# A change to a kernel

A Trainium2 kernel in Tile for eight cores. Each change is traced through the code before it is run; then its result is given, and at the end why.

## The inputs

From the reference program:

~~~python
D_MODEL = 2048
BATCH = 1
SEQ = 256
DEPTH = 2
GRID_W = 64
CTX_LEN = 256
GLA_HEADS = 4
GLA_DK = 256
GLA_DV = 256
GLA_KEY_W = GLA_HEADS * GLA_DK
GLA_VAL_W = GLA_HEADS * GLA_DV
GLA_GATE_RANK = 16
GLA_TAU = 16.0
GLA_CHUNK = 64
CONV_W = D_MODEL // 2
CONV_K = 3
POOL_W = D_MODEL
POOL_WINDOWS = (2, 4, 8, 16)
POOL_GROUP = POOL_W // len(POOL_WINDOWS)
E_SIZES = (GLA_KEY_W, GLA_VAL_W, GLA_GATE_RANK, GLA_GATE_RANK, GLA_KEY_W, GLA_VAL_W,
           CONV_W, CONV_W, CONV_W, CONV_W)
E_IN = sum(E_SIZES)
E_STATE_COLS = GLA_KEY_W + GLA_VAL_W + 2 * GLA_GATE_RANK
E_MIX = GLA_VAL_W + CONV_W
O_IN = 2 * POOL_W
LN_EPS = 1e-5
kernel_name = 'hybrid_gla_shortconv_pool_deepnorm_prefix'
_drawn_inputs = setup_float32
def setup_float32(seed: int = 0) -> dict:
    key = jax.random.key(0)
    ks = jax.random.split(key, 20)
    ne = (DEPTH + 1) // 2
    no = DEPTH // 2
    beta = (8.0 * DEPTH) ** -0.25
    def nrm(k, shape, s):
        return jax.random.normal(k, shape, jnp.float32) * s
    return {
        'x': nrm(ks[0], (BATCH, SEQ, D_MODEL), 1.0),
        'c': nrm(ks[1], (BATCH, D_MODEL), 1.0),
        'ctx': nrm(ks[2], (BATCH, CTX_LEN, D_MODEL), 1.0),
        'c_ctx': nrm(ks[3], (D_MODEL,), 1.0),
        'w_ada': nrm(ks[4], (DEPTH, D_MODEL, 3 * D_MODEL), 0.5 * D_MODEL ** -0.5),
        'b_ada': nrm(ks[5], (DEPTH, 3 * D_MODEL), 0.02),
        'ln_g': 1.0 + nrm(ks[6], (DEPTH, D_MODEL), 0.02),
        'ln_b': nrm(ks[7], (DEPTH, D_MODEL), 0.02),
        'w_in_e': nrm(ks[8], (ne, D_MODEL, E_IN), D_MODEL ** -0.5),
        'w_gate_f': nrm(ks[9], (ne, GLA_GATE_RANK, GLA_KEY_W), GLA_GATE_RANK ** -0.5),
        'b_gate_f': nrm(ks[10], (ne, GLA_KEY_W), 0.1),
        'w_gate_b': nrm(ks[11], (ne, GLA_GATE_RANK, GLA_KEY_W), GLA_GATE_RANK ** -0.5),
        'b_gate_b': nrm(ks[12], (ne, GLA_KEY_W), 0.1),
        'gla_norm_w': 1.0 + nrm(ks[13], (ne, GLA_DV), 0.02),
        'conv_w': nrm(ks[14], (ne, CONV_K, CONV_W), CONV_K ** -0.5),
        'w_out_e': nrm(ks[15], (ne, E_MIX, D_MODEL), beta * E_MIX ** -0.5),
        'w_in_o': nrm(ks[16], (no, D_MODEL, O_IN), D_MODEL ** -0.5),
        'w_pool': nrm(ks[17], (no, len(POOL_WINDOWS), POOL_GROUP, POOL_GROUP), POOL_GROUP ** -0.5),
        'pool_scale': 1.0 + nrm(ks[18], (no, POOL_W), 0.02),
        'w_out_o': nrm(ks[19], (no, POOL_W, D_MODEL), beta * POOL_W ** -0.5),
    }
def setup_float32(seed=0):
    import zlib
    import numpy as np
    out = dict(_drawn_inputs(seed))
    spreads = {}
    factors = {'ctx': 6.51,
     'c_ctx': 8.0,
     'b_ada': 6.833,
     'w_gate_f': 8.0,
     'b_gate_f': 8.0,
     'w_gate_b': 8.0,
     'b_gate_b': 8.0,
     'gla_norm_w': 48.163,
     'pool_scale': 49.293}
    for name, (base, spread) in spreads.items():
        noise = np.random.default_rng([zlib.crc32(name.encode()), seed]).standard_normal(out[name].shape)
        drawn = base * np.exp(spread * noise) if base else spread * noise
        out[name] = jnp.asarray(drawn.astype(out[name].dtype))
    for name, factor in factors.items():
        out[name] = (out[name] * factor).astype(out[name].dtype)
    return out
def setup_inputs():
    return {k: jnp.asarray(v).astype(jnp.bfloat16) for k, v in setup_float32(0).items()}
~~~

## The kernel

This version passes the check below. Parts that the changes do not touch are left out, as marked.

~~~python
import numpy as np
import ml_dtypes
from concourse import mybir
import concourse.bass as bass
from concourse.libnrt import PhysicalAddress, get_dma_mask_from_physical, logical_to_physical_core_id
BF = mybir.dt.bfloat16
F32 = mybir.dt.float32
ACT = mybir.ActivationFunctionType
ALU = mybir.AluOpType
AX = mybir.AxisListType
D = 2048
L = 256
KT = 16
EPS = 1e-5
ALPHA = 4.0 ** 0.25
SMALL = (1, 2, 4, 8, 16)
BIG = (32, 64, 128)
WINDOWS = (2, 4, 8, 16)
def input_shard_spec():
    every = ("core_a", "core_b", "hbm")
    return {
        "x": (None, None, every),
# ... lines 23 to 61 left out
def phys_of(arm, rank):
    base = arm.logical - arm.logical % 8
    return logical_to_physical_core_id(base + rank, arm.node_id_4)
# ... lines 65 to 68 left out
def arrivals(arm, rank):
    return bin(get_dma_mask_from_physical(phys_of(arm, rank), arm.pa.phys)).count("1")
def kernel(tc, ins, outs):
# ... lines 72 to 77 left out
    mg_d = nc.inline_tensor(mg_np, name="pool_mix_table")
    inv_d = nc.inline_tensor(inv_np, name="pool_count_table")
    PE, DVE, POOL, SP, SC = (mybir.EngineType.PE, mybir.EngineType.DVE, mybir.EngineType.Pool, mybir.EngineType.SP,
                             mybir.EngineType.Activation)
    sp = nc.sync.partition_id()
    with tc.sbuf_pool(name="sbuf", bufs=1) as pool, tc.psum_pool(name="psum", bufs=1) as ps, tc.manual_schedule():
        def sb(shape, dt, name, **kw):
            return pool.tile(shape, dt, name=name, **kw)
        def bank(name, i):
            return ps.tile([128, 512], F32, name=name, tag=f"bank{i}")
        def bankb(name, i):
            return ps.tile([128, 1024], BF, name=name, tag=f"bank{i}")
        mm = nc.tensor.matmul
        def warm(n):
            if n:
                w = bank("warm", 7)
                for _ in range(n):
                    mm(w[:], lhsT=wrm[:, 0:128], rhs=wrm[:], start=True, stop=True)
        tt_ = nc.vector.tensor_tensor
# ... lines 97 to 100 left out
        AB = sb([128, 2, 4, 256], BF, "AB")
        QG = sb([128, 2, 256], BF, "QG")
        CD = sb([128, 2, 2, 256], BF, "CD")
        ya_all = sb([128, 8, 256], BF, "ya_all")
        yb_all = sb([128, 8, 256], BF, "yb_all")
        o_recv = sb([128, 512], BF, "o_recv")
        mod1 = sb([128, 8, 4], F32, "mod1")
        t_all = [sb([128, 8, 256], BF, f"t_all{j}") for j in range(2)]
# ... lines 109 to 116 left out
        UX, UX1, UC, SAX, SAC, SB, SCD, SYA, SO, SYB, SM1, ST0, ST1, SST1, SZ, SZ0, SZ1, SSA, SSB, SGA, SGB = range(21)
        with tc.collective(replica_groups=group, shared_outs=shared, sems=21) as cc:
            S = cc.sems
            incs = {}
            def bcast(i, dst, src, pat):
                incs[i] = (cc.remote_dma_broadcast_einops(dst, src, remote_sem=S[i], repeat=pat), dst)
            def arrive(i):
                cc.wait_inc(S[i], incs[i][0], acquire=[incs[i][1]])
            def swap(sends, waits):
                for arm in tc.SwitchCoreId([POOL], n=128):
                    r = arm.logical % 8
                    for i, dst, src in sends:
                        cc.remote_dma(dst(r % 2), src(r % 2), remote_sem=S[i], **send_args(arm, r ^ 1))
                    for i, dst, *n in waits:
                        cc.wait_inc(S[i], arrivals(arm, r ^ 1) * (n[0] if n else 1), acquire=[dst(r % 2)])
            DEP = mybir.DependencyInfo(mybir.DependencyClass.Sync, mybir.DependencyReason.DATA)
            big = []
            def ld(out, in_, after=None, eng=None):
                i = (eng or nc.sync).dma_start(out=out, in_=in_)
                if after is not None:
                    for a in (after if isinstance(after, (list, tuple)) else [after]):
                        tc.add_manual_dep(i.ins, a.ins.name, DEP, reason="pace")
                return i
            def ldw(out, in_, after=None):
                deps = [big[-2]] if len(big) >= 2 else []
                if after is not None:
                    deps.append(after)
                big.append(ld(out, in_, after=deps))
# ... lines 145 to 147 left out
            ident = sb([128, 128], BF, "ident")
# ... lines 149 to 152 left out
            wB = sb([128, KT, 256], BF, "wB", tag="w8b")
            def halves(dst, src, after=None):
                v = src.rearrange("(k p) n -> p k n", p=128)
                for hh in range(2):
                    ldw(dst[:, 8 * hh:8 * hh + 8, :], v[:, 8 * hh:8 * hh + 8, :], after=after)
                    after = None
# ... lines 159 to 170 left out
            wv0 = [ins["w_ada"][0, :, bass.ds(a * D + sp * 256, 256)].rearrange("(k p) n -> p k n", p=128) for a in range(2)]
            def ld_ada(a, hh):
                big.append(ld(wada0[:, a, 8 * hh:8 * hh + 8, :], wv0[a][:, 8 * hh:8 * hh + 8, :]))
            wie = ins["w_in_e"][0]
# ... lines 175 to 201 left out
            ones_f = sb([128, 256], F32, "ones_f")
# ... lines 203 to 210 left out
            ident_f = sb([128, 128], F32, "ident_f")
# ... lines 212 to 242 left out
            cols = sb([128, 40], F32, "cols")
# ... lines 244 to 248 left out
            wBv = wie[:, bass.ds(2080 + par * 1024 + hd * 256, 256)].rearrange("(k p) n -> p k n", p=128)
            for hh in range(2):
                big.append(ld(wB[:, 8 * hh:8 * hh + 8, :], wBv[:, 8 * hh:8 * hh + 8, :], after=xev))
            bcast(UC, uTc[:], uo[1][:], "R p j f -> S p R j f")
            masks = sb([128, 11, 64], BF, "masks")
            ld(masks[:], mask_d[:], after=uev)
            wCD = sb([128, 2, KT, 256], BF, "wCD", tag="w16a")
            halves(wCD[:, 0], wie[:, bass.ds(5152 - par * 1024 + hd * 256, 256)])
            halves(wCD[:, 1], wie[:, bass.ds(6176 + par * 1024 + hd * 256, 256)])
            nla = [sb([128, 2, 256], F32, f"nla{v}") for v in range(2)]
            rT = [sb([64, 256], BF, f"rT{v}") for v in range(2)]
            gx = sb([128, 514], F32, "gx")
# ... lines 261 to 265 left out
            pend = []
            def fill(n):
                for _ in range(min(n, len(pend))):
                    f = pend.pop(0)
                    f()
            def ux(v, k):
                return uTx[k % 2][:, k // 2, :] if v == 0 else uTc[:, k // 2, k % 2, :]
            KORD = list(range(0, KT, 2)) + list(range(1, KT, 2))
# ... lines 274 to 280 left out
            def evac_r(v, aps):
                for t in range(2):
                    nc.vector.tensor_copy(out=rtk[v][:, t, 0:32], in_=aps[t][:, 256:288])
                    tt_(out=rtk[v][:, t, 32:64], in0=aps[t][:, 256:288], in1=rtk[v][:, t, 0:32], op=ALU.subtract)
            def evac_ab(v, aps):
                for t in range(2):
                    nc.scalar.copy(AB[:, bass.ds(acp, 1), 2 * v + t, :], aps[t][:, 0:256].unsqueeze(1))
            def gate_r(v):
                rp = bankb("rp", 1)
                for t in range(2):
                    nc.tensor.transpose(rp[0:64, 128 * t:128 * t + 128], rtk[v][:, t, :], ident[:])
                nc.scalar.copy(rT[v][:], rp[0:64, 0:256])
            def gate_zmm(v):
                zp = bank("zp", (2, 1)[v])
                for d in range(2):
                    mm(zp[:, 256 * d:256 * d + 256], lhsT=wg_bf[:, d, :], rhs=rT[v][:], start=True, stop=True)
                return zp
# ... lines 298 to 306 left out
            dfs = {}
            def level_diff(s, eng=None):
                sub = (eng or nc.vector).tensor_tensor
                nb = 128 // s
                df = sb([128, 2, 256], F32, f"df{s}", tag="df", bufs=8)
                opv = gop.rearrange("p (d b h s) -> p d b h s", d=2, b=nb, h=2)
                dfv = df[:].rearrange("p d (b h s) -> p d b h s", b=nb, h=2)
                ref = gref[:, :, s:257:2 * s].unsqueeze(3).to_broadcast([128, 2, nb, s])
                sub(out=dfv[:, :, :, 0, :], in0=ref, in1=opv[:, :, :, 0, :], op=ALU.subtract)
                sub(out=dfv[:, :, :, 1, :], in0=opv[:, :, :, 1, :], in1=ref, op=ALU.subtract)
                dfs[s] = df
# ... lines 318 to 320 left out
            tots = sb([128, 2], F32, "tots")
            def level_exp(s):
                des[s] = sb([128, 2, 256], BF, f"de{s}", tag="de", bufs=8)
                nc.scalar.activation(des[s][:], dfs[s][:], ACT.Exp, scale=-1.0 / 16)
            def projT(w, name, i):
                o = bank(name, i)
                for m in range(2):
                    for k in range(KT):
                        pend.append(lambda m=m, k=k: mm(o[:, 256 * m:256 * m + 256], lhsT=w[:, k, 128 * m:128 * m + 128], rhs=ux(0, k), start=k == 0, stop=k == KT - 1))
                return o
            kqk = sb([128, 3, 256], BF, "kqk")
            kcx = sb([128, 256], BF, "kcx")
            W = {}
            def level_mul(s, eng=None):
                mul = (eng or nc.vector).tensor_tensor
                nb = 128 // s
                w = sb([128, 2, 256], BF, f"wl{s}", tag="wl", bufs=8)
                wvw = w[:].rearrange("p d (b h s) -> p d b h s", b=nb, h=2)
                dev = des[s][:].rearrange("p d (b h s) -> p d b h s", b=nb, h=2)
                kv = kqk[:].rearrange("p d (b h s) -> p d b h s", b=nb, h=2)
                for h in range(2):
                    mul(out=wvw[:, :, :, h, :], in0=dev[:, :, :, h, :], in1=kv[:, h:h + 2, :, h, :], op=ALU.mult)
                W[s] = w
            cmb = sb([128, 11, 64], BF, "cmb")
            lev_ps = {}
            def score_mm(s):
                w = W[s]
                if s == 128:
                    mm(ab[:, 0, 128:256], lhsT=w[:, 0, 0:128], rhs=w[:, 0, 128:256], start=True, stop=True)
                    mm(ab[:, 1, 0:128], lhsT=w[:, 1, 128:256], rhs=w[:, 1, 0:128], start=True, stop=True)
                elif s == 64:
                    for t in range(2):
                        o = 128 * t
                        mm(ab[0:64, t, o + 64:o + 128], lhsT=w[:, 0, o:o + 64], rhs=w[:, 0, o + 64:o + 128], start=True, stop=True)
                        mm(ab[64:128, t, o:o + 64], lhsT=w[:, 1, o + 64:o + 128], rhs=w[:, 1, o:o + 64], start=True, stop=True)
                elif s == 32:
                    for t in range(2):
                        for h in range(2):
                            o, p0 = 128 * t + 64 * h, 64 * h
                            mm(ab[p0:p0 + 64, t, o:o + 64], lhsT=w[:, 0, o:o + 64], rhs=w[:, 0, o:o + 64], start=True, stop=True)
                    for t in range(2):
                        for h in range(2):
                            o, p0 = 128 * t + 64 * h, 64 * h
                            mm(ab[p0 + 32:p0 + 64, t, o:o + 32], lhsT=w[:, 1, o + 32:o + 64], rhs=w[:, 1, o:o + 32], start=True, stop=True)
                else:
                    n = SMALL[::-1].index(s)
                    c = bank("cps", 2 + n % 2)[:, 0:192].rearrange("p (a c) -> p a c", a=3)
                    lev_ps[s] = c
                    for t in range(2):
                        for b in range(4):
                            o = 128 * t + 32 * b
                            for d in range(2):
                                mm(c[32 * b:32 * b + 32, d, 32 * t:32 * t + 32], lhsT=w[:, d, o:o + 32], rhs=w[:, d, o:o + 32], start=True, stop=True)
                            if s == 16:
                                mm(c[32 * b:32 * b + 32, 2, 32 * t:32 * t + 32], lhsT=kqk[:, 0, o:o + 32], rhs=kqk[:, 1, o:o + 32], start=True, stop=True)
            def score_mask(s):
                n = SMALL[::-1].index(s)
                lo, hi = (0, 3) if n == 0 else (2 * n + 1, 2 * n + 3)
                tt_(out=cmb[:, lo:hi, :], in0=lev_ps[s][:, 0:hi - lo, :], in1=masks[:, lo:hi, :], op=ALU.mult)
            def score_sum(s):
                n = SMALL[::-1].index(s)
                lo, hi = (0, 3) if n == 0 else (2 * n + 1, 2 * n + 3)
                for i in range(lo, hi):
                    mm(red[:, 0:64], lhsT=ident[:], rhs=cmb[:, i, :], start=i == 0, stop=i == 10, skip_group_check=True)
# ... lines 385 to 397 left out
            nc.scalar.activation(pre[:], mhalf[:, 0:1], ACT.Exp)
            level_diff(128, nc.gpsimd)
            level_diff(32)
            level_diff(16)
            fill(64)
            bsend = sb([128, 256], BF, "bsend")
            nc.scalar.copy(bsend[:], bp[:, bass.ds((1 - acp) * 256, 256)])
            bev = nc.scalar.copy(QG[:, bass.ds(acp, 1), :], bp[:, bass.ds(acp * 256, 256)].unsqueeze(1))
            swap([(SB, lambda p: QG[:, p, :], lambda p: bsend[:])], [(SAX, lambda p: AB[:, 1 - p, 0:2, :])])
            woe = sb([128, KT, 256], BF, "woe")
            halves(woe, ins["w_out_e"][0], after=bev)
            wgt0 = sb([128, KT, 256], BF, "wgt0", tag="w8")
            halves(wgt0, ins["w_ada"][0, :, bass.ds(2 * D + sp * 256, 256)])
            level_exp(32)
            level_exp(16)
            a1 = proj_a(1)
            fill(11)
            kp = bankb("kp", 3)
            for t in range(2):
                nc.tensor.transpose(kp[:, 128 * t:128 * t + 128], AB[:, 0, t, bass.ds(pep * 128, 128)], ident[:])
            fill(11)
            level_diff(8)
            nc.vector.tensor_copy(out=kqk[:, 0, :], in_=kp[:, 0:256])
            nc.vector.tensor_copy(out=kqk[:, 2, :], in_=kp[:, 0:256])
            level_exp(8)
            level_diff(4)
            level_diff(64, nc.gpsimd)
            swap([], [(SB, lambda p: QG[:, 1 - p, :])])
            ts_(out=tots[:, 1:2], in0=gx[:, 513:514], scalar1=-1.0 / 16, scalar2=None, op0=ALU.mult)
            level_exp(4)
            ts_(out=kqk[:, 1, :], in0=QG[:, 0, :], scalar1=1.0 / 16, scalar2=None, op0=ALU.mult)
            abf = bank("ab", 0)
            ab = abf[:].rearrange("p (t i) -> p t i", t=2)
            red = bank("red", 7)
            level_mul(32)
            level_diff(2)
            level_exp(2)
            score_mm(32)
            fill(5)
            level_mul(16)
            level_diff(1)
            level_exp(1)
            score_mm(16)
            fill(64)
            level_mul(8)
            evac_r(1, a1)
            score_mm(8)
            cp_bank = projT(wCD[:, 0], "cp", 6)
            level_exp(128)
            level_exp(64)
            fill(3)
            gate_r(1)
            nc.scalar.activation(pre[:], mhalf[:, 0:1], ACT.Softplus)
            evac_ab(1, a1)
            score_mask(16)
            fill(3)
            z1 = gate_zmm(1)
            dp_bank = projT(wCD[:, 1], "dp", 4)
            score_sum(16)
            gate_act_z(1, z1)
# ... lines 458 to 460 left out
            wada1s = sb([128, 2, KT, 256], BF, "wada1s")
# ... lines 462 to 470 left out
            score_sum(4)
            level_mul(1)
            score_mask(2)
            score_mm(1)
            fill(3)
            score_sum(2)
            level_mul(64, nc.gpsimd)
            swap([], [(SAC, lambda p: AB[:, 1 - p, 2:4, :])])
            for a in range(2):
                halves(wada1s[:, a], ins["w_ada"][1, :, bass.ds(a * D + sp * 256, 256)])
            score_mask(1)
            score_mm(128)
            fill(3)
            score_sum(1)
            score_mm(64)
            gate_scan(1)
            ts_(out=tots[:, 0:1], in0=gc[:, 256:257], scalar1=-1.0 / 16, scalar2=None, op0=ALU.mult)
            nc.scalar.activation(kdec[:, 1, :], gc[:, 257:513], ACT.Exp, scale=-1.0 / 16)
            nc.scalar.activation(kdec[:, 0, :], gc[:, 1:257], ACT.Exp, scale=1.0 / 16, bias=tots[:, 0:1])
            kc = bankb("kc", 5)
            for t in range(2):
                nc.tensor.transpose(kc[:, 128 * t:128 * t + 128], AB[:, 0, 2 + t, bass.ds(pep * 128, 128)], ident[:])
            fill(12)
            st = [sb([128, 256], BF, f"st{i}") for i in range(2)]
            def abq(off):
                f = abf[:]
                return f[:, 0:512].rearrange("p (t w) -> p t w", t=4)[:, off:4 - off:3 - 2 * off, :]
            nc.scalar.copy(st[0][:].rearrange("p (t i) -> p t i", t=2), abq(0))
            nc.scalar.copy(st[1][:].rearrange("p (t i) -> p t i", t=2), abq(1))
            nc.scalar.activation(qdec[:, 0, :], gx[:, 1:257], ACT.Exp, scale=-1.0 / 16)
            nc.scalar.activation(qdec[:, 1, :], gx[:, 257:513], ACT.Exp, scale=1.0 / 16, bias=tots[:, 1:2])
# ... lines 502 to 527 left out
            os_ = [sb([128, 256], BF, f"os{t}", tag="ws", bufs=4) for t in range(2)]
            nc.scalar.copy(os_[0][:], op[0][:, 0:256])
            oev = nc.vector.tensor_copy(out=os_[1][:], in_=op[1][:, 0:256])
            swap([(SO, lambda p, t=t: o_recv[:, 256 * t:256 * t + 256], lambda p, t=t: os_[t][:]) for t in range(2)], [(SO, lambda p: o_recv[:], 2)])
            wio = [sb([128, KT, 256], BF, "wio0", tag="w8b"), sb([128, KT, 288], BF, "wio1", tag="wA")]
            wiov = [ins["w_in_o"][0, :, bass.ds(a * D + sp * 256, 256)].rearrange("(k p) n -> p k n", p=128) for a in range(2)]
            def ld_wio(a, hh, after=None):
                ldw(wio[a][:, 8 * hh:8 * hh + 8, 0:256], wiov[a][:, 8 * hh:8 * hh + 8, :], after=after)
            ld_wio(0, 0)
            ld_wio(0, 1)
            fill(64)
            cds = sb([128, 2, 256], BF, "cds", tag="wl", bufs=8)
            def evac_cd(i, b_):
                cdev = nc.scalar.copy(cds[:, i, :], b_[:, bass.ds((1 - acp) * 256, 256)])
                nc.scalar.copy(CD[:, bass.ds(acp, 1), i, :], b_[:, bass.ds(acp * 256, 256)].unsqueeze(1))
                return cdev
            evac_cd(0, cp_bank)
            gbs = sb([128, 256], F32, "gbs", tag="de", bufs=8)
# ... lines 546 to 551 left out
            for t in range(2):
                tt_(out=o_sum[t][:], in0=op[t][:, 0:256], in1=o_recv[:, 256 * t:256 * t + 256], op=ALU.add)
                nc.scalar.activation(o_sq[:], o_sum[t][:], ACT.Square, accum_out=ssq[:, t:t + 1])
            cdev = evac_cd(1, dp_bank)
            mgt = sb([128, 2, 256], BF, "mgt")
            ld(mgt[:], mg_d[bass.ds(hd, 1), :, :].rearrange("o (a p) t -> p (o a) t", p=128), after=cdev)
            invb = sb([128, 256], F32, "invb")
            ld(invb[:], inv_d[bass.ds(hd, 1), :].to_broadcast([128, 256]), after=cdev)
            sv = sb([128, 2], F32, "sv")
            ts_(out=sv[:], in0=ssq[:], scalar1=1.0 / 256, scalar2=EPS, op0=ALU.mult, op1=ALU.add)
            rr = sb([128, 2], F32, "rr")
            nc.gpsimd.tensor_tensor(out=rr[:], in0=sv[:], in1=mhalf[:, 0:2], op=ALU.pow)
            swap([(SCD, lambda p: CD[:, p], lambda p: cds[:])], [])
            on = sb([128, 2, 128], BF, "on")
            otp = bankb("otp", 2)
# ... lines 567 to 590 left out
            cv = sb([128, 4, 64], F32, "cv", tag="de", bufs=8)
            tt_(out=uc[:].rearrange("p r c -> p (r c)"), in0=CD[:, 0, 0, :], in1=CD[:, 0, 1, :], op=ALU.mult)
            stt(out=cv[:].rearrange("p r c -> p (r c)"), in0=CD[:, 0, 0, :], scalar=cols[:, 36:37], in1=CD[:, 0, 1, :], op0=ALU.mult, op1=ALU.mult)
            stt(out=cv[:, :, 1:64], in0=uc[:, :, 0:63], scalar=cols[:, 35:36], in1=cv[:, :, 1:64], op0=ALU.mult, op1=ALU.add)
            stt(out=cv[:, :, 0:63], in0=uc[:, :, 1:64], scalar=cols[:, 37:38], in1=cv[:, :, 0:63], op0=ALU.mult, op1=ALU.add)
            gab = sb([128, 256], F32, "gab", tag="de", bufs=8)
            nc.gpsimd.tensor_tensor(out=gab[:], in0=gas[:], in1=CD[:, 1, 0, :], op=ALU.mult)
            gt0 = sb([128, 2], F32, "gt0")
            tt_(out=gt0[:], in0=gp[:, 0:2], in1=cb[:, 4:6], op=ALU.add)
            m1s = sb([128, 4], F32, "m1s")
            tt_(out=m1s[:], in0=gp[:, 2:6], in1=cb[:, 6:10], op=ALU.add)
            ya = sb([128, 256], BF, "ya")
            yaev = tt_(out=ya[:], in0=gab[:], in1=cv[:].rearrange("p r c -> p (r c)"), op=ALU.mult)
            bcast(SYA, ya_all[:], ya[:], "R p f -> S p R f")
            bcast(SM1, mod1[:], m1s[:], "R p a -> S p R a")
            ld_wio(1, 0, yaev)
            ld_wio(1, 1, yaev)
            warm(3)
            arrive(SYB)
            o0 = [bank("o0", 0), bank("o0", 4)]
            for j in range(2):
                for r in range(8):
                    mm(o0[j][:, 0:256], lhsT=woe[:, r, 128 * j:128 * j + 128], rhs=yb_all[:, r, :], start=r == 0, stop=False)
            arrive(SYA)
            arrive(SM1)
            gmo = sb([128, 2], F32, "gmo")
            tt_(out=gmo[:], in0=m1s[:, 2:4], in1=cols[:, bass.ds(dv * 2, 2)], op=ALU.mult)
            gg = sb([128, 2], F32, "gg")
            tt_(out=gg[:], in0=gt0[:], in1=gmo[:], op=ALU.mult)
            axg = sb([128, 2, 256], F32, "axg", tag="df", bufs=8)
            for j in range(2):
                nc.scalar.mul(axg[:, j, :], ax[:, j, :], gmo[:, j:j + 1])
            tm = [sb([128, 256], BF, f"tm{j}") for j in range(2)]
            tf = [sb([128, 256], F32, f"tf{j}", tag="df", bufs=8) for j in range(2)]
            tsq = [sb([128, 256], BF, f"tsq{j}") for j in range(2)]
            tb = [sb([128, 256], BF, f"tb{j}") for j in range(2)]
            for j in range(2):
                for r in range(8):
                    mm(o0[j][:, 0:256], lhsT=woe[:, 8 + r, 128 * j:128 * j + 128], rhs=ya_all[:, r, :], start=False, stop=r == 7)
                stt(out=tm[j][:], in0=o0[j][:, 0:256], scalar=gg[:, j:j + 1], in1=axg[:, j, :], op0=ALU.mult, op1=ALU.add)
                bcast(ST0 + j, t_all[j][:], tm[j][:], "R p f -> S p R f")
            gm = sb([128, 8, 2, 2], F32, "gm")
            lng = cols[:, 0:16].rearrange("p (r j) -> p r j", j=2)
            lnbc = cols[:, 16:32].rearrange("p (r j) -> p r j", j=2)
            tt_(out=gm[:, :, :, 0], in0=mod1[:, :, 2:4], in1=lng, op=ALU.mult)
            tt_(out=gm[:, :, :, 1], in0=mod1[:, :, 2:4], in1=lnbc, op=ALU.mult)
            tt_(out=gm[:, :, :, 1], in0=gm[:, :, :, 1], in1=mod1[:, :, 0:2], op=ALU.add)
            gmb = sb([128, KT, 2], BF, "gmb")
            nc.vector.tensor_copy(out=gmb[:], in_=gm[:].rearrange("p r j c -> p (r j) c"))
            for j in range(2):
                stt(out=tf[j][:], in0=o0[j][:, 0:256], scalar=gt0[:, j:j + 1], in1=ax[:, j, :], op0=ALU.mult, op1=ALU.add)
                nc.scalar.activation(tsq[j][:], tf[j][:], ACT.Square)
                if j == 0:
                    nc.scalar.copy(tb[j][:], tf[j][:])
                else:
                    nc.vector.tensor_copy(out=tb[j][:], in_=tf[j][:])
            csp = bank("csp", 2)
            for a in range(2):
                for m in range(2):
                    for k in range(KT):
                        mm(csp[:, 4 * a + 2 * m:4 * a + 2 * m + 2], lhsT=wio[a][:, k, 128 * m:128 * m + 128], rhs=gmb[:, k, :], start=k == 0, stop=k == KT - 1)
            cst = sb([128, 4, 2], BF, "cst")
            nc.vector.tensor_copy(out=cst[:], in_=csp[:, 0:8].rearrange("p (m c) -> p m c", c=2))
            s1p = bank("s1p", 6)
            for q, src in enumerate((tb, tsq)):
                for t in range(2):
                    for j in range(2):
                        mm(s1p[:, 2 * q + t:2 * q + t + 1], lhsT=src[j][:, 128 * t:128 * t + 128], rhs=ones_bf[:, 0:1], start=j == 0, stop=j == 1)
            st1 = sb([128, 4], F32, "st1")
            sev = nc.vector.tensor_copy(out=st1[:], in_=s1p[:, 0:4])
            bcast(SST1, st1_all[:], st1[:], "R p f -> S p R f")
            lnb = sb([128, 4, 256], BF, "lnb")
            for i, nm in enumerate(("ln_g", "ln_b")):
                for l in range(2):
                    ld(lnb[:, 2 * l + i, :], ins[nm][l:l + 1, bass.ds(sp * 256, 256)].to_broadcast([128, 256]), after=sev)
            g1row = sb([1, 256], BF, "g1row")
            ld(g1row[:], ins["b_ada"][1:2, bass.ds(2 * D + sp * 256, 256)])
            wpl = sb([128, 4, 256], BF, "wpl")
            for h in range(2):
                half = par if h == 0 else (1 - par)
                ld(wpl[:, 2 * h:2 * h + 2, :],
                   ins["w_pool"][0, bass.ds(hd, 1), bass.ds(half * 256, 256), bass.ds(par * 256, 256)].rearrange("o (k p) n -> p (o k) n", p=128), after=sev)
            wada1g = sb([128, 2, KT, 256], BF, "wada1g", tag="w16a")
            halves(wada1g[:, 0], ins["w_ada"][1, :, bass.ds(2 * D + sp * 256, 256)], after=sev)
            woo = sb([128, KT, 256], BF, "woo", tag="w8")
            halves(woo, ins["w_out_o"][0])
            ctp = bankb("ctp", 5)
            for m in range(4):
                nc.tensor.transpose(ctp[0:2, 128 * m:128 * m + 128], cst[:, m, :], ident[:])
            csc = sb([2, 512], BF, "csc")
            nc.vector.tensor_copy(out=csc[:], in_=ctp[0:2, 0:512])
            a1p = bank("a1p", 3)
            for t in range(2):
                for j in range(2):
                    nc.tensor.transpose(a1p[:, 256 * t + 128 * j:256 * t + 128 * j + 128], tf[j][:, 128 * t:128 * t + 128], ident_f[:])
            a1r = sb([128, 512], F32, "a1r")
            nc.scalar.copy(a1r[:], a1p[:])
            arrive(ST0)
            arrive(ST1)
            arrive(SST1)
            xp = [bank("xp", 1), bank("xp", 3)]
            for j in range(2):
                for t in range(2):
                    for r in range(8):
                        mm(xp[t][:, 0:256], lhsT=t_all[j][:, r, 128 * t:128 * t + 128], rhs=wio[0][:, 2 * r + j, :], start=j == 0 and r == 0, stop=False, skip_group_check=True)
            def moments(src, name, k):
                tot = sb([128, 4], F32, name + "tot")
                nc.vector.tensor_reduce(out=tot[:], in_=src[:].rearrange("p r f -> p f r"), axis=AX.X, op=ALU.add)
                m2 = sb([128, 2], F32, name + "m2")
                stt(out=m2[:], in0=tot[:, 0:2], scalar=-k / (float(D) * D), in1=tot[:, 0:2], op0=ALU.mult, op1=ALU.mult)
                nmu = sb([128, 2], F32, name + "nmu")
                ts_(out=nmu[:], in0=tot[:, 0:2], scalar1=-1.0 / D, scalar2=None, op0=ALU.mult)
                ve = sb([128, 2], F32, name + "ve")
                stt(out=ve[:], in0=tot[:, 2:4], scalar=k / D, in1=m2[:], op0=ALU.mult, op1=ALU.add)
                ts_(out=ve[:], in0=ve[:], scalar1=0.0, scalar2=EPS * k, op0=ALU.max, op1=ALU.add)
                rstd = sb([128, 2], F32, name + "rstd")
                nc.gpsimd.tensor_tensor(out=rstd[:], in0=ve[:], in1=mhalf[:, 0:2], op=ALU.pow)
                return nmu, ve, rstd
# ... lines 709 to 712 left out
            dg1 = sb([128, 2, 128], F32, "dg1", tag="de", bufs=8)
# ... lines 714 to 717 left out
            def gfill(n):
                for _ in range(min(n, len(gpend))):
                    m, j, r = gpend.pop(0)
                    mm(gtp[m][:, 0:256], lhsT=wio[1][:, 2 * r + j, 128 * m:128 * m + 128], rhs=t_all[j][:, r, :], start=j == 0 and r == 0, stop=False, skip_group_check=True)
                    if j == 1 and r == 7:
                        mm(gtp[m][:, 0:256], lhsT=csc[:, 256 + 128 * m:256 + 128 * m + 128], rhs=nmT[:], start=False, stop=True, skip_group_check=True)
            nmp = bankb("nmp", 0)
            for t in range(2):
                nc.tensor.transpose(nmp[0:2, 128 * t:128 * t + 128], nms[:, t, :], ident[:])
            nmT = sb([2, 256], BF, "nmT")
            nc.vector.tensor_copy(out=nmT[:], in_=nmp[0:2, 0:256])
            gfill(3)
            xpb0 = sb([128, 256], BF, "xpb0", tag="wl", bufs=8)
            xpb1 = sb([128, 256], BF, "xpb1")
            for t in range(2):
                mm(xp[t][:, 0:256], lhsT=nmT[:, 128 * t:128 * t + 128], rhs=csc[:, 0:256], start=False, stop=True, skip_group_check=True)
            ts_(out=xpb0[:], in0=xp[0][:, 0:256], scalar1=rs1[:, 0:1], scalar2=None, op0=ALU.mult)
            nc.scalar.mul(xpb1[:], xp[1][:, 0:256], rs1[:, 1:2])
            lng2 = sb([128, 256], F32, "lng2")
            nc.gpsimd.tensor_scalar(out=lng2[:], in0=lnb[:, 2, :], scalar1=float(D) ** 0.5, scalar2=None, op0=ALU.mult)
            lna = sb([128, 2, 256], F32, "lna")
            nc.gpsimd.tensor_scalar(out=lna[:], in0=lnb[:, 0:2, :], scalar1=ALPHA, scalar2=None, op0=ALU.mult)
            rbp = bank("rbp", 5)
            for t in range(2):
                mm(rbp[:, 128 * t:128 * t + 128], lhsT=ones_f[:, 0:128], rhs=dg1[:, t, :], start=True, stop=True)
            zp = [bank("zp", 0), bank("zp", 2)]
            for j in range(2):
                for t in range(2):
                    mm(zp[j][:, 0:256], lhsT=(xpb0, xpb1)[t][:, 128 * j:128 * j + 128], rhs=mgt[:, t, :], start=t == 0, stop=t == 1)
            z_send = [sb([128, 256], BF, f"z_send{j}", tag="ws", bufs=4) for j in range(2)]
            nc.vector.tensor_copy(out=z_send[0][:], in_=zp[0][:, 0:256])
            nc.scalar.copy(z_send[1][:], zp[1][:, 0:256])
            swap([(SZ, lambda p, j=j: z_recv[:, j, :], lambda p, j=j: z_send[j][:]) for j in range(2)], [(SZ, lambda p: z_recv[:], 2)])
            rb1 = sb([128, 256], F32, "rb1", tag="de", bufs=8)
            nc.scalar.copy(rb1[:], rbp[:, 0:256])
            gfill(18)
            pp = [bank("pp", 3), bank("pp", 0)]
            gs = [sb([128, 256], F32, f"gs{j}", tag="de", bufs=8) for j in range(2)]
            zz = [sb([128, 256], BF, f"zz{j}") for j in range(2)]
            def gate_act(j):
                gpre = sb([128, 256], F32, f"gpre{j}", tag="df", bufs=8)
                tt_(out=gpre[:], in0=gtp[j][:, 0:256], in1=rb1[:], op=ALU.mult)
                nc.scalar.activation(gpre[:], gpre[:], ACT.Silu)
                stt(out=gs[j][:], in0=gpre[:], scalar=cols[:, 38 + j:39 + j], in1=invb[:], op0=ALU.mult, op1=ALU.mult)
# ... lines 762 to 771 left out
            ppi = sb([128, 256], F32, "ppi", tag="df", bufs=8)
            stt(out=ppi[:], in0=pp[1][:, 0:256], scalar=cols[:, 39:40], in1=invb[:], op0=ALU.mult, op1=ALU.mult)
            gpre1 = sb([128, 256], F32, "gpre1", tag="df", bufs=8)
            tt_(out=gpre1[:], in0=gtp[1][:, 0:256], in1=rb1[:], op=ALU.mult)
            nc.scalar.activation(gpre1[:], gpre1[:], ACT.Silu)
            tt_(out=zz[1][:], in0=ppi[:], in1=gpre1[:], op=ALU.mult)
            bcast(SZ1, z_all[1][:], zz[1][:], "R p f -> S p R f")
            a1 = [sb([128, 256], F32, f"a1{t}", tag="df", bufs=8) for t in range(2)]
            def residual(t):
                stt(out=a1[t][:], in0=a1r[:, 256 * t:256 * t + 256], scalar=nmu1[:, t:t + 1], in1=lna[:, 0, :], op0=ALU.add, op1=ALU.mult)
                stt(out=a1[t][:], in0=a1[t][:], scalar=rs1[:, t:t + 1], in1=lna[:, 1, :], op0=ALU.mult, op1=ALU.add)
            g1p = bank("g1p", 2)
            for k in range(KT):
                mm(g1p[:, 0:256], lhsT=sil[:, k, 0:1].to_broadcast([128, 128]), rhs=wada1g[:, 0, k, :], start=k == 0, stop=False)
            mm(g1p[:, 0:256], lhsT=ones_bf[0:1, :], rhs=g1row[:], start=False, stop=True)
            gt1 = sb([128, 256], F32, "gt1", tag="wl", bufs=8)
# ... lines 788 to 825 left out
~~~

## The check

Each version is built for the chip and then run in the instruction-level simulator with its race detector on. The run must end, and the outputs must be finite and agree with the reference within bounds. A version can fail by a data race, a semaphore race, a deadlock, NaN or inf, wrong values, a read of memory that it has not written, or a refusal by the build. The simulator fills memory that was never written with NaN and refuses most reads of bytes that still belong to an earlier tile. Tile gives a tile its slot at its first write; tiles of one tag take their slots in the order in which the code first writes them, while other ready work may be reordered; a deadlock over slots is found when the kernel is built.

## Change 1, to the kernel above

~~~diff
--- before.py
+++ after.py
@@ -254,7 +254,6 @@
             ld(masks[:], mask_d[:], after=uev)
             wCD = sb([128, 2, KT, 256], BF, "wCD", tag="w16a")
             halves(wCD[:, 0], wie[:, bass.ds(5152 - par * 1024 + hd * 256, 256)])
-            halves(wCD[:, 1], wie[:, bass.ds(6176 + par * 1024 + hd * 256, 256)])
             nla = [sb([128, 2, 256], F32, f"nla{v}") for v in range(2)]
             rT = [sb([64, 256], BF, f"rT{v}") for v in range(2)]
             gx = sb([128, 514], F32, "gx")
@@ -403,9 +402,10 @@
             bsend = sb([128, 256], BF, "bsend")
             nc.scalar.copy(bsend[:], bp[:, bass.ds((1 - acp) * 256, 256)])
             bev = nc.scalar.copy(QG[:, bass.ds(acp, 1), :], bp[:, bass.ds(acp * 256, 256)].unsqueeze(1))
+            halves(wCD[:, 1], wie[:, bass.ds(6176 + par * 1024 + hd * 256, 256)], after=bev)
             swap([(SB, lambda p: QG[:, p, :], lambda p: bsend[:])], [(SAX, lambda p: AB[:, 1 - p, 0:2, :])])
             woe = sb([128, KT, 256], BF, "woe")
-            halves(woe, ins["w_out_e"][0], after=bev)
+            halves(woe, ins["w_out_e"][0])
             wgt0 = sb([128, KT, 256], BF, "wgt0", tag="w8")
             halves(wgt0, ins["w_ada"][0, :, bass.ds(2 * D + sp * 256, 256)])
             level_exp(32)
@@ -415,31 +415,31 @@
             kp = bankb("kp", 3)
             for t in range(2):
                 nc.tensor.transpose(kp[:, 128 * t:128 * t + 128], AB[:, 0, t, bass.ds(pep * 128, 128)], ident[:])
-            fill(11)
+            fill(15)
             level_diff(8)
             nc.vector.tensor_copy(out=kqk[:, 0, :], in_=kp[:, 0:256])
             nc.vector.tensor_copy(out=kqk[:, 2, :], in_=kp[:, 0:256])
             level_exp(8)
-            level_diff(4)
+            swap([], [(SB, lambda p: QG[:, 1 - p, :])])
             level_diff(64, nc.gpsimd)
-            swap([], [(SB, lambda p: QG[:, 1 - p, :])])
             ts_(out=tots[:, 1:2], in0=gx[:, 513:514], scalar1=-1.0 / 16, scalar2=None, op0=ALU.mult)
-            level_exp(4)
             ts_(out=kqk[:, 1, :], in0=QG[:, 0, :], scalar1=1.0 / 16, scalar2=None, op0=ALU.mult)
             abf = bank("ab", 0)
             ab = abf[:].rearrange("p (t i) -> p t i", t=2)
             red = bank("red", 7)
             level_mul(32)
+            level_diff(4)
+            level_exp(4)
+            score_mm(32)
+            fill(3)
+            level_mul(16)
             level_diff(2)
             level_exp(2)
-            score_mm(32)
-            fill(5)
-            level_mul(16)
-            level_diff(1)
-            level_exp(1)
             score_mm(16)
             fill(64)
             level_mul(8)
+            level_diff(1)
+            level_exp(1)
             evac_r(1, a1)
             score_mm(8)
             cp_bank = projT(wCD[:, 0], "cp", 6)
@@ -447,8 +447,8 @@
             level_exp(64)
             fill(3)
             gate_r(1)
+            evac_ab(1, a1)
             nc.scalar.activation(pre[:], mhalf[:, 0:1], ACT.Softplus)
-            evac_ab(1, a1)
             score_mask(16)
             fill(3)
             z1 = gate_zmm(1)
@@ -476,8 +476,9 @@
             score_sum(2)
             level_mul(64, nc.gpsimd)
             swap([], [(SAC, lambda p: AB[:, 1 - p, 2:4, :])])
-            for a in range(2):
-                halves(wada1s[:, a], ins["w_ada"][1, :, bass.ds(a * D + sp * 256, 256)])
+            wav = [ins["w_ada"][1, :, bass.ds(a * D + sp * 256, 256)].rearrange("(k p) n -> p k n", p=128) for a in range(2)]
+            for a, hh in ((0, 0), (0, 1), (1, 0)):
+                ldw(wada1s[:, a, 8 * hh:8 * hh + 8, :], wav[a][:, 8 * hh:8 * hh + 8, :])
             score_mask(1)
             score_mm(128)
             fill(3)
@@ -487,10 +488,11 @@
             ts_(out=tots[:, 0:1], in0=gc[:, 256:257], scalar1=-1.0 / 16, scalar2=None, op0=ALU.mult)
             nc.scalar.activation(kdec[:, 1, :], gc[:, 257:513], ACT.Exp, scale=-1.0 / 16)
             nc.scalar.activation(kdec[:, 0, :], gc[:, 1:257], ACT.Exp, scale=1.0 / 16, bias=tots[:, 0:1])
+            fill(8)
             kc = bankb("kc", 5)
             for t in range(2):
                 nc.tensor.transpose(kc[:, 128 * t:128 * t + 128], AB[:, 0, 2 + t, bass.ds(pep * 128, 128)], ident[:])
-            fill(12)
+            fill(4)
             st = [sb([128, 256], BF, f"st{i}") for i in range(2)]
             def abq(off):
                 f = abf[:]
@@ -533,8 +535,7 @@
             wiov = [ins["w_in_o"][0, :, bass.ds(a * D + sp * 256, 256)].rearrange("(k p) n -> p k n", p=128) for a in range(2)]
             def ld_wio(a, hh, after=None):
                 ldw(wio[a][:, 8 * hh:8 * hh + 8, 0:256], wiov[a][:, 8 * hh:8 * hh + 8, :], after=after)
-            ld_wio(0, 0)
-            ld_wio(0, 1)
+            ldw(wada1s[:, 1, 8:16, :], wav[1][:, 8:16, :], after=oev)
             fill(64)
             cds = sb([128, 2, 256], BF, "cds", tag="wl", bufs=8)
             def evac_cd(i, b_):
@@ -552,11 +553,7 @@
             for t in range(2):
                 tt_(out=o_sum[t][:], in0=op[t][:, 0:256], in1=o_recv[:, 256 * t:256 * t + 256], op=ALU.add)
                 nc.scalar.activation(o_sq[:], o_sum[t][:], ACT.Square, accum_out=ssq[:, t:t + 1])
-            cdev = evac_cd(1, dp_bank)
-            mgt = sb([128, 2, 256], BF, "mgt")
-            ld(mgt[:], mg_d[bass.ds(hd, 1), :, :].rearrange("o (a p) t -> p (o a) t", p=128), after=cdev)
-            invb = sb([128, 256], F32, "invb")
-            ld(invb[:], inv_d[bass.ds(hd, 1), :].to_broadcast([128, 256]), after=cdev)
+            ld_wio(0, 0, evac_cd(1, dp_bank))
             sv = sb([128, 2], F32, "sv")
             ts_(out=sv[:], in0=ssq[:], scalar1=1.0 / 256, scalar2=EPS, op0=ALU.mult, op1=ALU.add)
             rr = sb([128, 2], F32, "rr")
@@ -595,16 +592,16 @@
             stt(out=cv[:, :, 0:63], in0=uc[:, :, 1:64], scalar=cols[:, 37:38], in1=cv[:, :, 0:63], op0=ALU.mult, op1=ALU.add)
             gab = sb([128, 256], F32, "gab", tag="de", bufs=8)
             nc.gpsimd.tensor_tensor(out=gab[:], in0=gas[:], in1=CD[:, 1, 0, :], op=ALU.mult)
+            ya = sb([128, 256], BF, "ya")
+            yaev = tt_(out=ya[:], in0=gab[:], in1=cv[:].rearrange("p r c -> p (r c)"), op=ALU.mult)
+            bcast(SYA, ya_all[:], ya[:], "R p f -> S p R f")
             gt0 = sb([128, 2], F32, "gt0")
             tt_(out=gt0[:], in0=gp[:, 0:2], in1=cb[:, 4:6], op=ALU.add)
             m1s = sb([128, 4], F32, "m1s")
             tt_(out=m1s[:], in0=gp[:, 2:6], in1=cb[:, 6:10], op=ALU.add)
-            ya = sb([128, 256], BF, "ya")
-            yaev = tt_(out=ya[:], in0=gab[:], in1=cv[:].rearrange("p r c -> p (r c)"), op=ALU.mult)
-            bcast(SYA, ya_all[:], ya[:], "R p f -> S p R f")
             bcast(SM1, mod1[:], m1s[:], "R p a -> S p R a")
+            ld_wio(0, 1, yaev)
             ld_wio(1, 0, yaev)
-            ld_wio(1, 1, yaev)
             warm(3)
             arrive(SYB)
             o0 = [bank("o0", 0), bank("o0", 4)]
@@ -620,6 +617,14 @@
             axg = sb([128, 2, 256], F32, "axg", tag="df", bufs=8)
             for j in range(2):
                 nc.scalar.mul(axg[:, j, :], ax[:, j, :], gmo[:, j:j + 1])
+            gm = sb([128, 8, 2, 2], F32, "gm")
+            lng = cols[:, 0:16].rearrange("p (r j) -> p r j", j=2)
+            lnbc = cols[:, 16:32].rearrange("p (r j) -> p r j", j=2)
+            tt_(out=gm[:, :, :, 0], in0=mod1[:, :, 2:4], in1=lng, op=ALU.mult)
+            tt_(out=gm[:, :, :, 1], in0=mod1[:, :, 2:4], in1=lnbc, op=ALU.mult)
+            tt_(out=gm[:, :, :, 1], in0=gm[:, :, :, 1], in1=mod1[:, :, 0:2], op=ALU.add)
+            gmb = sb([128, KT, 2], BF, "gmb")
+            nc.vector.tensor_copy(out=gmb[:], in_=gm[:].rearrange("p r j c -> p (r j) c"))
             tm = [sb([128, 256], BF, f"tm{j}") for j in range(2)]
             tf = [sb([128, 256], F32, f"tf{j}", tag="df", bufs=8) for j in range(2)]
             tsq = [sb([128, 256], BF, f"tsq{j}") for j in range(2)]
@@ -629,14 +634,6 @@
                     mm(o0[j][:, 0:256], lhsT=woe[:, 8 + r, 128 * j:128 * j + 128], rhs=ya_all[:, r, :], start=False, stop=r == 7)
                 stt(out=tm[j][:], in0=o0[j][:, 0:256], scalar=gg[:, j:j + 1], in1=axg[:, j, :], op0=ALU.mult, op1=ALU.add)
                 bcast(ST0 + j, t_all[j][:], tm[j][:], "R p f -> S p R f")
-            gm = sb([128, 8, 2, 2], F32, "gm")
-            lng = cols[:, 0:16].rearrange("p (r j) -> p r j", j=2)
-            lnbc = cols[:, 16:32].rearrange("p (r j) -> p r j", j=2)
-            tt_(out=gm[:, :, :, 0], in0=mod1[:, :, 2:4], in1=lng, op=ALU.mult)
-            tt_(out=gm[:, :, :, 1], in0=mod1[:, :, 2:4], in1=lnbc, op=ALU.mult)
-            tt_(out=gm[:, :, :, 1], in0=gm[:, :, :, 1], in1=mod1[:, :, 0:2], op=ALU.add)
-            gmb = sb([128, KT, 2], BF, "gmb")
-            nc.vector.tensor_copy(out=gmb[:], in_=gm[:].rearrange("p r j c -> p (r j) c"))
             for j in range(2):
                 stt(out=tf[j][:], in0=o0[j][:, 0:256], scalar=gt0[:, j:j + 1], in1=ax[:, j, :], op0=ALU.mult, op1=ALU.add)
                 nc.scalar.activation(tsq[j][:], tf[j][:], ACT.Square)
@@ -644,13 +641,24 @@
                     nc.scalar.copy(tb[j][:], tf[j][:])
                 else:
                     nc.vector.tensor_copy(out=tb[j][:], in_=tf[j][:])
-            csp = bank("csp", 2)
-            for a in range(2):
+            cst = [sb([128, 2, 2], BF, f"cst{a}") for a in range(2)]
+            csc = [sb([2, 256], BF, f"csc{a}") for a in range(2)]
+            def colsum(a):
+                csp = bank("csp", 2)
                 for m in range(2):
                     for k in range(KT):
-                        mm(csp[:, 4 * a + 2 * m:4 * a + 2 * m + 2], lhsT=wio[a][:, k, 128 * m:128 * m + 128], rhs=gmb[:, k, :], start=k == 0, stop=k == KT - 1)
-            cst = sb([128, 4, 2], BF, "cst")
-            nc.vector.tensor_copy(out=cst[:], in_=csp[:, 0:8].rearrange("p (m c) -> p m c", c=2))
+                        mm(csp[:, 2 * m:2 * m + 2], lhsT=wio[a][:, k, 128 * m:128 * m + 128], rhs=gmb[:, k, :], start=k == 0, stop=k == KT - 1)
+                nc.vector.tensor_copy(out=cst[a][:], in_=csp[:, 0:4].rearrange("p (m c) -> p m c", c=2))
+            def colsum_t(a):
+                ctp = bankb("ctp", 5)
+                for m in range(2):
+                    nc.tensor.transpose(ctp[0:2, 128 * m:128 * m + 128], cst[a][:, m, :], ident[:])
+                nc.vector.tensor_copy(out=csc[a][:], in_=ctp[0:2, 0:256])
+            colsum(0)
+            a1p = bank("a1p", 3)
+            for t in range(2):
+                for j in range(2):
+                    nc.tensor.transpose(a1p[:, 256 * t + 128 * j:256 * t + 128 * j + 128], tf[j][:, 128 * t:128 * t + 128], ident_f[:])
             s1p = bank("s1p", 6)
             for q, src in enumerate((tb, tsq)):
                 for t in range(2):
@@ -658,7 +666,15 @@
                         mm(s1p[:, 2 * q + t:2 * q + t + 1], lhsT=src[j][:, 128 * t:128 * t + 128], rhs=ones_bf[:, 0:1], start=j == 0, stop=j == 1)
             st1 = sb([128, 4], F32, "st1")
             sev = nc.vector.tensor_copy(out=st1[:], in_=s1p[:, 0:4])
+            colsum_t(0)
+            a1r = sb([128, 512], F32, "a1r")
+            nc.scalar.copy(a1r[:], a1p[:])
             bcast(SST1, st1_all[:], st1[:], "R p f -> S p R f")
+            ld_wio(1, 1, sev)
+            mgt = sb([128, 2, 256], BF, "mgt")
+            ld(mgt[:], mg_d[bass.ds(hd, 1), :, :].rearrange("o (a p) t -> p (o a) t", p=128), after=sev)
+            invb = sb([128, 256], F32, "invb")
+            ld(invb[:], inv_d[bass.ds(hd, 1), :].to_broadcast([128, 256]), after=sev)
             lnb = sb([128, 4, 256], BF, "lnb")
             for i, nm in enumerate(("ln_g", "ln_b")):
                 for l in range(2):
@@ -671,28 +687,18 @@
                 ld(wpl[:, 2 * h:2 * h + 2, :],
                    ins["w_pool"][0, bass.ds(hd, 1), bass.ds(half * 256, 256), bass.ds(par * 256, 256)].rearrange("o (k p) n -> p (o k) n", p=128), after=sev)
             wada1g = sb([128, 2, KT, 256], BF, "wada1g", tag="w16a")
-            halves(wada1g[:, 0], ins["w_ada"][1, :, bass.ds(2 * D + sp * 256, 256)], after=sev)
+            halves(wada1g[:, 0], ins["w_ada"][1, :, bass.ds(2 * D + sp * 256, 256)])
             woo = sb([128, KT, 256], BF, "woo", tag="w8")
             halves(woo, ins["w_out_o"][0])
-            ctp = bankb("ctp", 5)
-            for m in range(4):
-                nc.tensor.transpose(ctp[0:2, 128 * m:128 * m + 128], cst[:, m, :], ident[:])
-            csc = sb([2, 512], BF, "csc")
-            nc.vector.tensor_copy(out=csc[:], in_=ctp[0:2, 0:512])
-            a1p = bank("a1p", 3)
-            for t in range(2):
-                for j in range(2):
-                    nc.tensor.transpose(a1p[:, 256 * t + 128 * j:256 * t + 128 * j + 128], tf[j][:, 128 * t:128 * t + 128], ident_f[:])
-            a1r = sb([128, 512], F32, "a1r")
-            nc.scalar.copy(a1r[:], a1p[:])
             arrive(ST0)
             arrive(ST1)
             arrive(SST1)
             xp = [bank("xp", 1), bank("xp", 3)]
-            for j in range(2):
-                for t in range(2):
-                    for r in range(8):
-                        mm(xp[t][:, 0:256], lhsT=t_all[j][:, r, 128 * t:128 * t + 128], rhs=wio[0][:, 2 * r + j, :], start=j == 0 and r == 0, stop=False, skip_group_check=True)
+            def xp_mm(j, t):
+                for r in range(8):
+                    mm(xp[t][:, 0:256], lhsT=t_all[j][:, r, 128 * t:128 * t + 128], rhs=wio[0][:, 2 * r + j, :], start=j == 0 and r == 0, stop=False, skip_group_check=True)
+            xp_mm(0, 0)
+            xp_mm(0, 1)
             def moments(src, name, k):
                 tot = sb([128, 4], F32, name + "tot")
                 nc.vector.tensor_reduce(out=tot[:], in_=src[:].rearrange("p r f -> p f r"), axis=AX.X, op=ALU.add)
@@ -720,37 +726,39 @@
                     m, j, r = gpend.pop(0)
                     mm(gtp[m][:, 0:256], lhsT=wio[1][:, 2 * r + j, 128 * m:128 * m + 128], rhs=t_all[j][:, r, :], start=j == 0 and r == 0, stop=False, skip_group_check=True)
                     if j == 1 and r == 7:
-                        mm(gtp[m][:, 0:256], lhsT=csc[:, 256 + 128 * m:256 + 128 * m + 128], rhs=nmT[:], start=False, stop=True, skip_group_check=True)
+                        mm(gtp[m][:, 0:256], lhsT=csc[1][:, 128 * m:128 * m + 128], rhs=nmT[:], start=False, stop=True, skip_group_check=True)
+            xp_mm(1, 0)
             nmp = bankb("nmp", 0)
             for t in range(2):
                 nc.tensor.transpose(nmp[0:2, 128 * t:128 * t + 128], nms[:, t, :], ident[:])
             nmT = sb([2, 256], BF, "nmT")
             nc.vector.tensor_copy(out=nmT[:], in_=nmp[0:2, 0:256])
-            gfill(3)
+            xp_mm(1, 1)
             xpb0 = sb([128, 256], BF, "xpb0", tag="wl", bufs=8)
             xpb1 = sb([128, 256], BF, "xpb1")
             for t in range(2):
-                mm(xp[t][:, 0:256], lhsT=nmT[:, 128 * t:128 * t + 128], rhs=csc[:, 0:256], start=False, stop=True, skip_group_check=True)
+                mm(xp[t][:, 0:256], lhsT=nmT[:, 128 * t:128 * t + 128], rhs=csc[0][:], start=False, stop=True, skip_group_check=True)
             ts_(out=xpb0[:], in0=xp[0][:, 0:256], scalar1=rs1[:, 0:1], scalar2=None, op0=ALU.mult)
             nc.scalar.mul(xpb1[:], xp[1][:, 0:256], rs1[:, 1:2])
+            gfill(4)
             lng2 = sb([128, 256], F32, "lng2")
             nc.gpsimd.tensor_scalar(out=lng2[:], in0=lnb[:, 2, :], scalar1=float(D) ** 0.5, scalar2=None, op0=ALU.mult)
             lna = sb([128, 2, 256], F32, "lna")
             nc.gpsimd.tensor_scalar(out=lna[:], in0=lnb[:, 0:2, :], scalar1=ALPHA, scalar2=None, op0=ALU.mult)
-            rbp = bank("rbp", 5)
-            for t in range(2):
-                mm(rbp[:, 128 * t:128 * t + 128], lhsT=ones_f[:, 0:128], rhs=dg1[:, t, :], start=True, stop=True)
             zp = [bank("zp", 0), bank("zp", 2)]
             for j in range(2):
                 for t in range(2):
                     mm(zp[j][:, 0:256], lhsT=(xpb0, xpb1)[t][:, 128 * j:128 * j + 128], rhs=mgt[:, t, :], start=t == 0, stop=t == 1)
+            rbp = bank("rbp", 5)
+            for t in range(2):
+                mm(rbp[:, 128 * t:128 * t + 128], lhsT=ones_f[:, 0:128], rhs=dg1[:, t, :], start=True, stop=True)
             z_send = [sb([128, 256], BF, f"z_send{j}", tag="ws", bufs=4) for j in range(2)]
             nc.vector.tensor_copy(out=z_send[0][:], in_=zp[0][:, 0:256])
             nc.scalar.copy(z_send[1][:], zp[1][:, 0:256])
             swap([(SZ, lambda p, j=j: z_recv[:, j, :], lambda p, j=j: z_send[j][:]) for j in range(2)], [(SZ, lambda p: z_recv[:], 2)])
             rb1 = sb([128, 256], F32, "rb1", tag="de", bufs=8)
             nc.scalar.copy(rb1[:], rbp[:, 0:256])
-            gfill(18)
+            gfill(12)
             pp = [bank("pp", 3), bank("pp", 0)]
             gs = [sb([128, 256], F32, f"gs{j}", tag="de", bufs=8) for j in range(2)]
             zz = [sb([128, 256], BF, f"zz{j}") for j in range(2)]
@@ -776,6 +784,8 @@
             nc.scalar.activation(gpre1[:], gpre1[:], ACT.Silu)
             tt_(out=zz[1][:], in0=ppi[:], in1=gpre1[:], op=ALU.mult)
             bcast(SZ1, z_all[1][:], zz[1][:], "R p f -> S p R f")
+            colsum(1)
+            colsum_t(1)
             a1 = [sb([128, 256], F32, f"a1{t}", tag="df", bufs=8) for t in range(2)]
             def residual(t):
                 stt(out=a1[t][:], in0=a1r[:, 256 * t:256 * t + 256], scalar=nmu1[:, t:t + 1], in1=lna[:, 0, :], op0=ALU.add, op1=ALU.mult)
~~~

### Trace

1. Hunks in the diff's order.
- `wCD[:, 1]` load (tag w16a) moves to after `bev`, and `woe` loses `after=bev`.
- Score phase: `fill(11)` becomes `fill(15)`; the SB wait moves before `level_diff(64, nc.gpsimd)`; levels 4, 2 and 1 move later (tags df, de).
- `evac_ab(1, a1)` precedes the Softplus `pre`.
- `wada1s` loads in quarters, the last after `oev`; `fill(12)` is split into 8 and 4 around `kc` (bank 5).
- `wio` halves move to after `evac_cd(1)`, `yaev` and `sev`; `mgt` and `invb` load after `sev`.
- `ya` and its broadcast precede `gt0` and `m1s`; the `gm`/`gmb` block moves ahead of `tm`.
- `csp`/`cst`/`csc` split by a into `colsum(a)` (bank 2) and `colsum_t(a)` (bank 5); `a1p` (bank 3) moves before `s1p`.
- `xp` matmuls become `xp_mm(j, t)`; the gate tail reads `csc[1]`; `gfill(3)` and `gfill(18)` become 4 and 12; `rbp` follows `zp`.
- `colsum(1)` and `colsum_t(1)` follow `bcast(SZ1, ...)`.

2. Does a reader of `wCD[:, 1]` precede its new load? The only printed reader is the lambda list of `projT(wCD[:, 1], "dp", 4)`, created after `z1` and long after the load in code. `wCD[:, 0]` stays early, for `projT(wCD[:, 0], "cp", 6)`. This closes on those lines.

3. Do the reordered levels outrun a tag? Df order becomes 128, 32, 16, 8, 64, 4, 2, 1: eight tiles for `bufs=8`. Printed `level_exp` calls for 4, 2 and 1 each follow their `level_diff`. The multiplications for 32, 16 and 8 follow their exponentials, and `level_mul(1)` is far later. `kqk[:, 1, :]` is written from `QG[:, 0, :]`, still before `level_mul(32)`. No early read here.

4. Can the SB wait, now earlier on Pool, block the peer? The SB send stands in an earlier `swap`, and its source `bsend` comes from a ScalarE copy of `bp`. Nothing in that send needs `level_diff(64)`. The wait has its sender ahead of it; it closes.

5. Fill counts: cp and dp queue 32 matmuls each. `fill(8)` plus `fill(4)` equals the old 12, and `fill(64)` still stands before `evac_cd(0, cp_bank)`, so both banks are drained before evacuation. The early `fill(64)` drains the earlier list as before.

6. `wada1s`: three `ldw` calls cover (0,0), (0,1) and (1,0); the `oev` call covers `[:, 1, 8:16, :]`. All 32 k-slices are written. Its readers lie in omitted lines; the last quarter is issued before lines 567 to 590, which lead to the printed `gp` reads. `oev` depends on `op[1]`; whether omitted lines read `wada1s` before that cannot be seen.

7. `wio`: (0,0) after `evac_cd(1)`, (0,1) and (1,0) after `yaev`, (1,1) after `sev`. `colsum(0)` reads only `wio[0]`, written in full in code before it. `sev` comes from `s1p`, which needs `tb` and `tsq`, not `wio[1]`, so there is no cycle. `mgt` is read at `zp` and `invb` later still, both after their loads.

8. `gm` reads `mod1` after `arrive(SM1)`, so the move is covered. `gmb` is written before `colsum(0)`. `ya` needs `gab` and `cv`, not `gt0`, so its earlier broadcast is sound.

9. Banks: `colsum(0)` uses bank 2 and is copied to `cst[0]`; `colsum_t(0)` uses bank 5 and is copied to `csc[0]`. VectorE reads PSUM and writes SBUF, legal per its table. `a1p` in bank 3 is copied to `a1r` before `xp[1]` is first written. `xp` keeps its order j=0 then j=1, with start only at j=0, r=0, so one accumulation group per bank holds. Its tail reads `csc[0][:]`, shape [2, 256], written by `colsum_t(0)` before.

10. Who writes `csc[1]`, and when? The tile is made with `csc = [sb([2, 256], BF, f"csc{a}") for a in range(2)]`. The only write in the new names is `nc.vector.tensor_copy(out=csc[a][:], ...)` inside `colsum_t(a)`. Printed calls are `colsum_t(0)` after `sev`, and `colsum_t(1)` after `bcast(SZ1, ...)`. Omitted lines are unchanged, and these helper names are new, so those lines hold no new call.

11. Who reads it first? `gfill` executes `if j == 1 and r == 7:` and then `mm(gtp[m]..., lhsT=csc[1][:, 128 * m:128 * m + 128], rhs=nmT[:], start=False, stop=True, ...)`. The `gpend` initialization is omitted, but each m needs eight r for two j: 16 items, 32 for both gates. Pops: `gfill(4)` reaches 4 and `gfill(12)` reaches 16, exactly one gate's worth if m is outermost. On that order the first trip is (0,0,0), a middle one (0,1,0), and the sixteenth (0,1,7), which emits the `csc[1][:, 0:128]` read inside `gfill(12)`. In another order the tail falls in a later fill.

12. Could every tail matmul still come after `colsum_t(1)`? `tt_(out=gpre1[:], in0=gtp[1][:, 0:256], in1=rb1[:], op=ALU.mult)` consumes gate 1, and its result feeds `zz[1]` and `bcast(SZ1, ...)`. All that is printed before `colsum(1)`. So gate 1's tail is either emitted before the write of `csc[1]` or missing when `gpre1` reads. Omitted lines 762 to 771 decide how many pops occur, but neither choice gives the right gate: the mean correction uses `csc[1]`, computed from `wio[1]` and `gmb`, before it exists.

13. Can the schedule rescue it? A read placed earlier in code than the tile's first write has no producer to follow. Tile tracks a write after an earlier read as a reuse dependency, not as a source for that read. Even a reordering of independent work cannot move `colsum_t(1)` ahead as the read's producer. The old code wrote `csc[:, 256:512]` before `arrive(ST0)`, ahead of all gate matmuls; the split dropped that order.

14. Other late places: `colsum(1)` takes bank 2 after `zp[1]` was evacuated to `z_send[1]`, and `g1p` in bank 2 follows; `colsum_t(1)` takes bank 5 after `rbp` was copied into `rb1`. These raise no separate fault.

15. Weighing: the certain fault is `csc[1]` consumed by the gate tail before anything writes it. The read concerns a tile with no first write and so no slot, so an unwritten-memory read is the expected form. A refusal by the build at the slotless operand is another face of that same order; wrong values follow only if the tail were never emitted. The forecast is failure by a read of memory never written.

Verdict before the run: it reads memory that it has not written, or goes out of bounds (chance of passing: 3 in 100).

### Result

The version read memory that it had not written, or went out of bounds.

~~~text
concourse.bass_interp.WorkerFailure: Worker process crashed during simulation: 1 (exit code 1), 2 (exit code 1), 3 (exit code 1), 4 (exit code 1), 5 (exit code 1), 6 (exit code 1), 7 (exit code 1), 8 (exit code 1)
Worker 1 raised RuntimeError: Attempt to read data for sbuf tensor csc1_2442 (id: 134) accessed memory that's uninitialized
(The other workers' errors are in this exception's `raised`, and on stderr.)
~~~

## Trying a fix

Steps 10 to 13 found this fault. The tensor `csc1_2442` in the message of worker 1 (id 134) is their `csc[1]`; workers 1 to 8 all crashed. The pair must stand ahead of every possible tail; before `gfill(12)`, banks 2 and 5 are already evacuated.

~~~diff
--- before.py
+++ after.py
@@ -759,4 +759,6 @@
             rb1 = sb([128, 256], F32, "rb1", tag="de", bufs=8)
             nc.scalar.copy(rb1[:], rbp[:, 0:256])
+            colsum(1)
+            colsum_t(1)
             gfill(12)
             pp = [bank("pp", 3), bank("pp", 0)]
@@ -785,6 +787,4 @@
             tt_(out=zz[1][:], in0=ppi[:], in1=gpre1[:], op=ALU.mult)
             bcast(SZ1, z_all[1][:], zz[1][:], "R p f -> S p R f")
-            colsum(1)
-            colsum_t(1)
             a1 = [sb([128, 256], F32, f"a1{t}", tag="df", bufs=8) for t in range(2)]
             def residual(t):
~~~

`csc[1]` gains its producer before the sixteenth pop, the earliest tail. `wio[1]` and `gmb` are complete; `zp[1]` leaves bank 2 into `z_send[1]`, and `rbp` leaves bank 5 into `rb1`, before the helpers write. The risks sit in left-out lines: the banks of `gtp`, and whether a later `gfill` pops the 16 items left after 4 and 12. A too small count there would spoil gate 1. The old counts, 3 and 18, suggest a generous last fill. Chance of passing: 85 in 100.

The patched version passed the check.

The run confirms that `csc[1]` now has its producer ahead of the tails; it was not run on a chip. The patch cures the fault. It gives up the late place after `bcast(SZ1, ...)`, and puts no gate product between `colsum(1)` and its transposes. Directly after `gfill(4)`, banks 2 and 5 are free as well. "The sixteenth pop, the earliest tail" and the generous last fill were guesses at left-out lines.

## Why change 1 failed

The check's rule decides: most reads of memory never written are refused, this matmul's read of `csc[1]` among them. Before the change one copy filled `csc` for both halves, which protected the gate tail.

The gate would be wrong on a chip too (not run): the Trainium skill's tensor-engine page says matmuls start and complete in program order, so the tail would run before the transposes that `csc[1]` is copied from, and would multiply leftover SBUF bytes into the gate.

The trace in hindsight. The forecast before the first run was right. Steps 10 to 12 decided it, and their counts stand.

Step 4 is false in "the SB wait, now earlier on Pool": by default `cc.wait_inc` executes nothing and holds no engine; later uses of the acquired `QG` slice wait.

Step 15 is false in "a tile with no first write and so no slot": `colsum_t(1)` writes it later, and the simulator reached the read, so the build did not refuse it. That settles its doubt between build refusal and an unwritten read.

Step 11's order of `gpend` and step 6's `wada1s` readers rested on left-out lines. The pass of the patched version does not show that order, since the pair now precedes the sixteenth pop.

To carry over. When a shared precomputation is split into per-half helper calls and one call is moved later, find the first deferred consumer, counting the pops of the pending list, and check that the call writing that half comes before it.
